# A change to a kernel

A Trainium2 kernel in Tile. Each change is traced through the code before it is run; then its result is given, and at the end why.

## The inputs

From the reference program:

~~~python
D_MODEL = 1024
BATCH = 1
SEQ = 512
DEPTH = 1
GLA_HEADS = 4
GLA_DK = 128
GLA_DV = 256
GLA_GATE_RANK = 16
GLA_GATE_NORM = 16.0
GLA_CHUNK = 64
SWA_HEADS = 16
SWA_KV_HEADS = 4
SWA_HEAD_DIM = 64
SWA_WINDOW = 128
SWA_BLOCK = 128
ROPE_THETA = 500000.0
ROPE_DIM = SWA_HEAD_DIM // 4
PEER_HEADS = 8
PEER_NKEYS = 128
PEER_EXPERTS = PEER_NKEYS * PEER_NKEYS
PEER_QDIM = 256
PEER_TOPK = 16
PEER_TOKEN_BLOCK = 128
NORM_EPS = 1e-6
GLA_KW = GLA_HEADS * GLA_DK
GLA_VW = GLA_HEADS * GLA_DV
SWA_QW = SWA_HEADS * SWA_HEAD_DIM
SWA_KVW = SWA_KV_HEADS * SWA_HEAD_DIM
IN_SPLITS = (GLA_KW, GLA_KW, GLA_VW, GLA_VW, GLA_GATE_RANK, SWA_QW, SWA_KVW, SWA_KVW, D_MODEL, D_MODEL)
IN_WIDTH = sum(IN_SPLITS)
IN_SPLIT_POINTS = tuple(int(v) for v in np.cumsum(IN_SPLITS)[:-1])
N_HEADS_A = 8
HEAD_DIM_A = 64
ROPE_DIM_A = HEAD_DIM_A // 4
NOPE_DIM_A = HEAD_DIM_A - ROPE_DIM_A
KV_RANK = 128
IDX_HEADS = 8
IDX_DIM = 32
IDX_ROPE_DIM = IDX_DIM // 4
TOPK_MAX = 256
N_HEADS_B = 8
def setup_inputs(seed=0):
    out = dict(first_inputs(seed))
    for name, value in second_inputs(seed + 1).items():
        if name != "x":
            out[name + "_2"] = value
    return out
def setup_inputs(seed=0):
    import zlib
    import numpy as np
    out = dict(_drawn_inputs(seed))
    spreads = {}
    factors = {'norm_mix_g': 3.385,
     'b_gk': 3.519,
     'gla_norm_g': 6.246,
     'q_norm_g': 8.0,
     'k_norm_g': 8.0,
     'attn_sinks': 64.0,
     'norm_ffn_g': 8.0,
     'w_peer_q': 3.375,
     'peer_sub_keys': 3.372,
     'peer_u': 3.667,
     'peer_v': 3.343,
     'g_mix_2': 3.458,
     'g_kv_2': 28.946,
     'g_out_a_2': 64.0,
     'g_out_b_2': 64.0,
     'g_ffn_2': 37.198}
    for name, (base, spread) in spreads.items():
        noise = np.random.default_rng([zlib.crc32(name.encode()), seed]).standard_normal(out[name].shape)
        drawn = base * np.exp(spread * noise) if base else spread * noise
        out[name] = jnp.asarray(drawn.astype(out[name].dtype))
    for name, factor in factors.items():
        out[name] = (out[name] * factor).astype(out[name].dtype)
    return out
~~~

## The kernel

This version passes the check below. Parts that the changes do not touch are left out, as marked.

~~~python
from contextlib import ExitStack
import numpy as np
import concourse.bass as bass
import concourse.tile as tile
from concourse import mybir
F32 = mybir.dt.float32
F32R = mybir.dt.float32r
F16 = mybir.dt.float16
I32 = mybir.dt.int32
U32 = mybir.dt.uint32
AF = mybir.ActivationFunctionType
ALU = mybir.AluOpType
# ... lines 13 to 15 left out
P = 128
T = 512
# ... lines 18 to 22 left out
TD = T - 32 * NSET
# ... lines 24 to 34 left out
        self.at, self.n, self.parts = {}, 0, []
# ... lines 36 to 38 left out
        self.at[name] = (self.n, a.shape[1])
# ... lines 40 to 60 left out
def layout(inp):
# ... lines 62 to 66 left out
    sp = np.cumsum([0, 512, 512, 1024, 1024, 16, 1024, 256, 256, 1024, 1024])
    s = {n: w[:, sp[i]:sp[i + 1]] for i, n in enumerate(
# ... lines 69 to 107 left out
    sp = np.cumsum([0, 512, 128, 16, 256, 32, 8, 512, 512, 512, 8])
    s = {n: w[:, sp[i]:sp[i + 1]] for i, n in enumerate(
# ... lines 110 to 112 left out
    pack = _zpad(np.concatenate([w[:, sp[1]:sp[6]], s["fb"]], 1), 512)
# ... lines 114 to 127 left out
    a["keys2"] = k2
    a["pu2"] = np.ascontiguousarray(f["peer_u_2"][0].reshape(P, P, KT, P).transpose(1, 3, 2, 0).reshape(P, P, 1024))
    a["pn2"] = f["peer_u_2"][0]
    a["pm2"] = f["peer_v_2"][0]
    a["pv2"] = _vunits(f["peer_v_2"][0])
    c2.add("b_ada", _col(f["b_ada_2"][0]))
    c2.add("g_mix", _col(f["g_mix_2"][0]))
    c2.add("g_ffn", _col(f["g_ffn_2"][0]))
    c2.add("g_final", _col(f["g_final_2"]))
    c2.add("g_out", np.concatenate([_col(f["g_out_a_2"][0]), _col(f["g_out_b_2"][0])], 1))
    a["g_kv"] = np.ascontiguousarray(np.broadcast_to(f["g_kv_2"], (P, P)))
    c2.add("b_forget", f["b_forget_2"])
    fr = [(500000.0 ** (-np.arange(0, n, 2, dtype=np.float32) / np.float32(n))).astype(np.float32) for n in (16, 8)]
    c2.add("freq", np.concatenate(fr)[None])
    k = np.arange(T)[None, :]
    a["causal"] = np.where(k <= 384 + i[:, None], 0.0, NEG).astype(np.float32)
    a["consts2"] = c2.array()
    c.at.update({"2" + n: v for n, v in c2.at.items()})
    return a, c.at
class Kern:
    def __init__(self, ctx, tc, ins, cat, outs, upto, dbg):
        self.ctx, self.tc, self.nc = ctx, tc, tc.nc
        self.ins, self.cat, self.outs, self.upto, self.dbg = ins, cat, outs, upto, dbg
        self.alt, self.alt2 = 0, 0
# ... lines 152 to 158 stand in the diff
    def wsplit(self, src, raw_p, hi_p, lo_p, lo_eng=None):
        nc = self.nc
        raw = raw_p.tile([P, 1024], F32, tag="wraw", name="wraw")
        nc.sync.dma_start(raw, src)
        hi = hi_p.tile([P, 1024], F32R, tag="whi", name="whi")
        nc.scalar.copy(hi, raw)
        lo = lo_p.tile([P, 1024], F32R, tag="wlo", name="wlo")
        if lo_eng is None:
            self.alt ^= 1
            lo_eng = nc.vector if self.alt else nc.gpsimd
        lo_eng.tensor_sub(lo, raw, hi.bitcast(F32))
        return hi, lo
    def stream(self, srcs):
        self.srcs, self.raws, self.units, self.bg = list(srcs), [], [], []
    def load(self):
        if self.srcs:
            raw = self.wr.tile([P, 1024], F32, tag="wraw", name="wraw")
            self.nc.sync.dma_start(raw, self.srcs.pop(0))
            self.raws.append(raw)
    def halve(self, lo_eng=None):
        if not self.raws:
            return
        raw = self.raws.pop(0)
        hi = self.wh.tile([P, 1024], F32R, tag="whi", name="whi")
# ... lines 183 to 187 left out
        else:
            if lo_eng is None:
# ... lines 190 to 195 left out
    def unit(self, lo_eng=None, ahead=True):
        if not self.units:
            self.halve(lo_eng)
        w = self.units.pop(0)
        if ahead and not self.units:
            self.halve(lo_eng)
        return w
    def back(self, n=1):
        for _ in range(n):
            while self.bg:
                try:
                    next(self.bg[0])
                    break
                except StopIteration:
                    self.bg.pop(0)
    def streamM(self, x, pss, done, n=512, lo_eng=None, each=None, first=0):
        for u in range(first, 4):
            hi, lo = self.unit(lo_eng)
            for i in range(4):
# ... lines 215 to 222 left out
                if each is not None:
                    each(u, i)
    def streamT(self, x, lo_eng=None):
        ps = self.pa()
        self.mmU(self.unit(lo_eng), x, ps)
        return ps
# ... lines 229 to 243 left out
    def projM(self, srcs, x, pss, n=512, mid=None, pre=None):
        for u in range(4):
            if u == 3 and mid is not None:
                mid()
            hi, lo = pre.pop(0) if pre else self.wsplit(srcs[u], self.wr, self.wh, self.wl)
# ... lines 249 to 264 left out
    def square(self, x, k, eng=None, s=slice(0, T), new=None):
# ... lines 266 to 275 left out
        else:
            q = (sq(k % 2) if new is None else new())[:, :s.stop - s.start]
            nc.scalar.activation(q, x[:, k, s], AF.Square)
            (eng or nc.gpsimd).tensor_add(self.ssq[:, s], self.ssq[:, s], q)
    def rms(self, tiles=range(4)):
# ... lines 281 to 294 left out
    def bcast(self, r, tiles=range(4)):
# ... lines 296 to 299 left out
    def boundary(self, made, norm, used, nk=KT):
        halves = range(0, 2), range(2, 4)
        def go(g, n=99):
            for _ in range(n):
                if next(g, self) is self:
                    break
        go(made(0))
        m = made(1)
# ... lines 308 to 325 left out
        for _ in range(KT):
# ... lines 327 to 331 left out
    def run(self):
# ... lines 333 to 342 left out
        mk = lambda name, bufs: ctx.enter_context(tc.tile_pool(name=name, bufs=bufs, reuse_waits="tile"))
        xp, self.nrm = mk("xT", 1), mk("nrm", 1)
# ... lines 345 to 358 left out
        with ExitStack() as es:
# ... lines 360 to 367 left out
            def finish(made):
                self.boundary(made, (gs[:, 0:8], sh1), self.first_halves(), 4)
# ... lines 370 to 390 left out
    def final(self, made):
        g = self.c("2g_final")
        def norm(rb, half):
            s = HALF[half]
# ... lines 395 to 400 left out
        for _ in made(0):
            pass
        m = made(1)
        next(m)
        r = self.rms(range(0, 2))
        next(m)
        next(m)
        n = norm(self.bcast(r, range(0, 2)), 0)
        next(n)
        for _ in m:
            pass
        self.rms(range(2, 4))
        for _ in n:
            pass
        for _ in norm(self.bcast(r, range(2, 4)), 1):
            pass
    def tmp(self):
        self.alt2 ^= 1
        return self.nrm.tile([P, T], F32, tag=f"sq{self.alt2}", name="tmp")
# ... lines 420 to 423 left out
    def norm_steps(self, g, shift, rb, half=None):
        V, S = self.nc.vector, self.nc.scalar
        s = slice(0, T) if half is None else HALF[half]
        t = None if half is None else self.nrm.tile([P, T], F32, tag=f"sq{half}", name="hb")
        hs = {}
        def scaled(k):
            hs[k] = self.nrm.tile([P, T], F32, tag=f"sq{k % 2}", name="h") if half is None else t[:, HALF[k % 2]]
            V.scalar_tensor_tensor(hs[k], self.xT[:, k, s], g[:, k:k + 1], rb[:, s], op0=ALU.mult, op1=ALU.mult)
        scaled(0)
        for k in range(KT):
            hi, lo = [x[:, k, s] for x in self.h]
            pool = half is not None and k in POOLK
            add = shift is not None
# ... lines 437 to 445 left out
            if add:
                V.scalar_tensor_tensor(lo, hs.pop(k), shift[:, k:k + 1], hi.bitcast(F32), op0=ALU.add,
                                       op1=ALU.subtract)
            else:
                (self.nc.gpsimd if pool else V).tensor_sub(lo, hs.pop(k), hi.bitcast(F32))
            yield
    def out_halves(self, ws, x, add, new):
        def made(half):
            s = HALF[half]
            for n in (6, 7):
# ... lines 456 to 462 left out
                if half:
# ... lines 464 to 470 left out
        return made
    def query_halves(self):
        self.pq = [self.pa(), self.pa()]
        ws = []
        def used(half):
            s = HALF[half]
            for n in range(2):
                if not half:
                    ws.append(self.units.pop(0))
                for k in range(KT):
# ... lines 481 to 483 left out
                    if (half, n, k) == (0, 0, 3):
                        self.halve("both")
                    yield
                if half:
# ... lines 488 to 491 left out
    def attn1(self):
        nc, tc, ins = self.nc, self.tc, self.ins
        V, S, G, PE = nc.vector, nc.scalar, nc.gpsimd, nc.tensor
# ... lines 495 to 502 left out
        with ExitStack() as es, tc.manual_schedule():
            mk = lambda name, bufs: es.enter_context(tc.tile_pool(name=name, bufs=bufs, reuse_waits="tile"))
# ... lines 505 to 509 left out
            gates = []
            def gate(pg, tag="ma"):
                th = self.tmp()
                S.activation(th, pg, AF.Tanh, scale=0.5)
                sg = two.tile([P, T], F32, tag=tag, name="sg")
                V.scalar_tensor_tensor(sg, th, 1.0, pg, op0=ALU.add, op1=ALU.mult)
                return sg
            with ExitStack() as e2:
                mk2 = lambda name, bufs: e2.enter_context(tc.tile_pool(name=name, bufs=bufs, reuse_waits="tile"))
# ... lines 519 to 528 left out
                with ExitStack() as e3:
                    mk3 = lambda name, bufs: e3.enter_context(tc.tile_pool(name=name, bufs=bufs, reuse_waits="tile"))
                    last = self.gla(h, gv, o_sb, mk3, s1, kx, qx, qT, kT, lambda: gates.append(gate(self.streamT(h, V))))
                self.swa(kx, qx, qT, kT, swabias, mk2, h, lambda *a: gates.append(gate(*a)), last,
                         lambda: gates.append(self.streamT(h, V)))
            big2 = mk("abig2", 1)
            big3 = mk("abig3", 1)
            oa = [big2.tile([P, KT, T], F32R, name=n) for n in ("oah", "oal")]
            ob = [big3.tile([P, KT, T], F32R, name=n) for n in ("obh", "obl")]
            mg = [big3.tile([P, KT, T], F32R, name=n) for n in ("mgh", "mgl")]
            gh = big2.tile([P, 2], F32, name="gh")
            V.tensor_scalar(gh, self.c("g_gla"), 0.5, None, op0=ALU.mult)
            for n in range(8):
                hd, e = n // 2, n % 2
                pt = self.pb()
                for i in range(4):
                    self.transpose(pt[:, i * P:(i + 1) * P], o_sb[:, hd, i, e * P:(e + 1) * P])
                sg = gates.pop(0) if n < 3 else gate(gates.pop(0))
                if n in (0, 2, 4, 6, 7):
                    gates.append(self.streamT(h, V))
                V.scalar_tensor_tensor(sg, pt, gh[:, e:e + 1], sg, op0=ALU.mult, op1=ALU.mult)
                self.split(sg, oa[0][:, n, :], oa[1][:, n, :], G)
                pt = self.pb()
                for i in range(4):
                    self.transpose(pt[:, i * P:(i + 1) * P], qx[:, i, n * P:(n + 1) * P])
                tt = two.tile([P, T], F32, tag="mb", name="obf")
                V.tensor_copy(tt, pt)
                self.split(tt, ob[0][:, n, :], ob[1][:, n, :], G)
                del sg, tt
            del qx
            ada = self.modulation(big.tile([P, 4, D], F32, tag="qx", name="ada"))
# ... lines 560 to 571 stand in the diff
                V.tensor_add(m[0], m[0], m[1])
                self.split(m[0], mg[0][:, n, :], mg[1][:, n, :])
                if n:
                    nc.sync.dma_start(xT[:, n, :], ins["xT"][:, n, :])
                    if n == 1:
                        nc.sync.dma_start(xT[:, 0, :], ins["xT"][:, 0, :])
            def add(n, po, s=slice(0, T)):
                V.scalar_tensor_tensor(xT[:, n, s], po, 0.5, xT[:, n, s], op0=ALU.mult, op1=ALU.add)
            angles = self.angles()
            for _ in ada:
                pass
            for n in range(6):
                po = self.streamT(mg, V)
                ws = n == 5 and [self.unit(V), self.unit(ahead=False)]
                add(n, po)
                self.square(xT, n)
                if n in (0, 1, 3):
                    next(angles)
            del po
            made = self.out_halves(ws, mg, add,
                                   lambda: two.tile([P, T], F32, tag="ma", name="sq"))
            self.boundary(made, (self.c("g_ffn"), None), self.query_halves())
    def modulation(self, t):
        nc, ins = self.nc, self.ins
        V, mod, gs = nc.vector, self.mod, self.gs
        sc1, sc2 = mod[:, 8:16], mod[:, 32:40]
        cb = t[:, 0, :]
        nc.sync.dma_start(cb, ins["cb"])
        def load(n):
            if n < 48:
                nc.sync.dma_start(t[:, 1 + n % 3, :], ins["wadaT"][n])
        for n in range(3):
            load(n)
        yield
        for hf in range(2):
            c, th = cb[:, hf * 512:hf * 512 + 512], self.tmp()
            nc.scalar.activation(th, c, AF.Tanh, scale=0.5)
            V.scalar_tensor_tensor(c, th, 1.0, c, op0=ALU.add, op1=ALU.mult)
            del th
        yield
        for n in range(48):
            w = t[:, 1 + n % 3, :]
            V.tensor_tensor_reduce(w, w, cb, 0.5, 0.0, ALU.mult, ALU.add, mod[:, n:n + 1])
            load(n + 3)
            yield
# ... lines 617 to 619 left out
    def first(self, h, gv):
        nc, tc, xT = self.nc, self.tc, self.xT
        V, S = nc.vector, nc.scalar
        g = self.c("g_mix")
        src = self.ins["xT"]
        with tc.tile_pool(name="xg", bufs=1, reuse_waits="tile") as xp:
# ... lines 626 to 633 left out
            for _ in range(5):
# ... lines 635 to 637 left out
            for k in range(KT):
                S.activation(xg[0][:, k, :], xT[:, k, :], AF.Copy, scale=g[:, k:k + 1])
# ... lines 640 to 644 left out
            def each(u, i):
                nonlocal r
                if r is None and u < 2:
                    self.square(xT, 4 * u + i, V)
                elif r is None and i == 1:
# ... lines 650 to 653 left out
            for b in range(2):
                pv = [self.pa() for _ in range(4)]
                def done(i):
                    d = gv[:, i, b * 512:(b + 1) * 512]
                    if i % 2:
                        S.activation(d, pv[i], AF.Copy, scale=r[:, i:i + 1])
# ... lines 660 to 664 left out
    def gla(self, h, gv, o_sb, mk, s1, kx, qx, qT, kT, gate):
        nc, tc, ins = self.nc, self.tc, self.ins
        V, S, G, PE = nc.vector, nc.scalar, nc.gpsimd, nc.tensor
# ... lines 668 to 676 left out
        for a in atts:
            G.memset(a, 0.0)
        w = [t.rearrange("p (k n) -> p k n", n=P) for t in self.unit(ahead=False)]
        V.tensor_copy(w[0][:, :, 16:32], w[1][:, :, 16:32].bitcast(F32))
        self.halve()
        pg = self.pa()
        for k in range(KT):
            for n in range(2):
                PE.matmul(pg[:32, :], w[0][:, k, :32], h[n][:, k, :], start=(k == n == 0), stop=(k == KT - 1 and n == 1))
        glr = one.tile([32, T], F32, name="glr")
        S.copy(glr, pg[:32, :])
        del w, pg
# ... lines 689 to 691 left out
        def gates(hd):
# ... lines 693 to 697 left out
            S.activation(bs[hd], bs[hd], AF.Exp, scale=-1.0)
            V.tensor_scalar(zs[hd], zs[hd], 0.0, None, op0=ALU.min)
        def decays(hd):
            z, b = zs[hd], bs[hd]
            S.activation(b, b, AF.Ln, bias=self.ones[:, 0:1])
            G.tensor_sub(z, z, b)
        def project(n, bg=0):
            pp = self.streamT(h, V)
            self.back(bg)
            t = two.tile([P, T], F32, tag=n, name=n)
            S.activation(t, pp, AF.Copy, scale=1.0 if n == "k" else 128.0 ** -0.5)
            return t
        def exps(hd):
# ... lines 711 to 717 left out
            S.activation(d2, d2, AF.Exp, scale=1.0 / 16)
            S.activation(qe, ke, AF.Exp, scale=1.0 / 16)
            S.activation(ke, ke, AF.Exp, scale=-1.0 / 16)
            S.activation(b, b, AF.Exp, scale=1.0 / 16)
# ... lines 722 to 741 left out
        def outputs(hd, q, att, kend):
# ... lines 743 to 751 left out
            for i in range(4):
# ... lines 753 to 760 left out
                for c in range(2):
                    n = 2 * i + c
                    nxt = update(n + 1) if n < 6 else None
                    if st is not None:
                        PE.matmul(po[c * 64:(c + 1) * 64, :256], q[:, n * 64:(n + 1) * 64], st,
                                  start=False, stop=True)
                    if n < 7:
                        ns = two.tile([P, 256], F32, tag="st", name="st")
                        if st is None:
# ... lines 770 to 782 left out
        def decay():
            for hd in range(4):
                gates(hd)
# ... lines 786 to 793 left out
        for b in range(3):
            pv = [self.pa() for _ in range(4)]
# ... lines 796 to 825 left out
    def swa_rope(self, kx, qx, one):
        nc, ins = self.nc, self.ins
        V, S, G = nc.vector, nc.scalar, nc.gpsimd
        tabs = {}
        for n in ("q", "k"):
            g = self.c("gr" + n)
            for t, (half, cs) in enumerate(((0, "cos"), (1, "sin"), (1, "cos"), (0, "sin"))):
                tt = one.tile([P, 4, 8], F32, name=f"rt{n}{t}")
                G.tensor_mul(tt, self.c(cs).rearrange("p (a b) -> p a b", b=8),
                             g[:, None, half * 8:half * 8 + 8].to_broadcast([P, 4, 8]))
                tabs[n, t] = tt
        ss = one.tile([P, 4, 20], F32, name="ss")
        def norm_rope(n, nh, i, si):
# ... lines 839 to 844 left out
            for t, src in enumerate((x1, x2, x2, x1)):
                rr = r4[:, t, :nh, :]
                G.tensor_mul(rr, src, tabs[n, t][:, i:i + 1, :].to_broadcast([P, nh, 8]))
                r.append(rr)
            G.tensor_sub(x1, r[0], r[1])
            G.tensor_add(x2, r[2], r[3])
# ... lines 851 to 869 left out
    def features(self, kx, qx, qT, kT, i):
        V, S = self.nc.vector, self.nc.scalar
# ... lines 872 to 874 left out
        for q in range(2):
# ... lines 876 to 878 left out
            S.activation(qT[:, q * 4:q * 4 + 4, ts], pt.rearrange("p (a b) -> p a b", b=P), AF.Copy,
                         scale=self.c("gcq"))
# ... lines 881 to 884 left out
    def swa(self, kx, qx, qT, kT, swabias, mk, h, gate, first, later):
        nc, tc, ins = self.nc, self.tc, self.ins
        V, S, G, PE = nc.vector, nc.scalar, nc.gpsimd, nc.tensor
# ... lines 888 to 892 left out
        def scores(i, g):
# ... lines 894 to 898 left out
            pss = [self.pa() for _ in range(2)]
# ... lines 900 to 920 left out
        def flip(i, g, pr, den, mx):
# ... lines 922 to 924 left out
            for b in range(2 if i else 1):
# ... lines 926 to 928 left out
                tt = two.tile([P, 4, P], F32, tag=f"pT{b}", name="pT")
                if b:
                    put.append((tt.rearrange("p a b -> p (a b)"), pt))
                else:
                    V.tensor_copy(tt.rearrange("p a b -> p (a b)"), pt)
                pT.append(tt)
# ... lines 935 to 946 left out
        for n in range(18):
            i, g = n // 4, n % 4
            nxt = (i, g) + scores(i, g) if n < 16 else None
            if n == 0:
                pg = self.streamT(h, V)
            if n == 16:
                later()
            if nxt is not None:
                nxt = (i, g) + exps(*nxt)
            c = a[:2] + flip(*a) if a is not None else None
            while put:
                S.copy(*put.pop(0))
            if n == 0:
                self.features(kx, qx, qT, kT, 2)
                gate(pg)
                del pg
            elif n == 1:
                first()
                gate(self.streamT(h, V), "mb")
            elif n == 4:
                self.features(kx, qx, qT, kT, 3)
            if b is not None:
# ... lines 969 to 972 left out
        V = self.nc.vector
        for s, w, v, x in lists:
            V.max(v[:, 0:8], s)
        for s, w, v, x in lists:
            V.max_index(x[:, 0:8], v[:, 0:8], s)
        for s, w, v, x in lists:
            V.match_replace(w, v[:, 0:8], s, -3.0e38)
        for s, w, v, x in lists:
            V.max(v[:, 8:16], w)
        for s, w, v, x in lists:
            V.max_index(x[:, 8:16], v[:, 8:16], w)
    def select(self, i, sv, si, sp, sp2, out, later, force):
        nc = self.nc
        V, S, G, PE = nc.vector, nc.scalar, nc.gpsimd, nc.tensor
        yield 0
        cand = self.nrm.tile([P, 8, NCAND], F32, tag="ssq", name="cand")
        v1, v2 = sv[:, :, 0, :], sv[:, :, 1, :]
        runs = [(0, 1), (1, 1), (2, 1), (3, 1), (4, 1), (5, 3), (8, 8)]
        for a, m in runs:
            n = CAND[a]
            o = cand[:, :, OFF[a]:OFF[a] + m * n].rearrange("p h (a b) -> p h a b", b=n)
            V.tensor_tensor(o, v1[:, :, a:a + m, None].to_broadcast([P, 8, m, n]),
                            v2[:, :, None, 0:n].to_broadcast([P, 8, m, n]), op=ALU.add)
# ... lines 996 to 1004 stand in the diff
        V.tensor_tensor(gate, best, best[:, :, 0:1].to_broadcast([P, 8, 16]), op=ALU.subtract)
        sm = sp.tile([P, 8], F32, tag="sm", name="sm")
        yield 0.2
        def exps():
            S.activation(gate, gate, AF.Exp)
            S.activation(sm[:, 0:1], self.ones[:, 0:1], AF.Gelu)
        exp = later(exps, None)
        p16 = sp.tile([P, 8, 16], F16, tag="p16", name="p16")
        V.tensor_copy(p16, pos)
        ix = sp.tile([P, 8, 2, 16], F16, tag="ix", name="ix")
        V.tensor_copy(ix, si)
        dl = sp.tile([P, 8, 16], F16, tag="dl", name="dl")
        V.tensor_copy(dl[:, :, 0:1], ix[:, :, 0, 0:1])
        V.tensor_tensor(dl[:, :, 1:16], ix[:, :, 0, 1:16], ix[:, :, 0, 0:15], op=ALU.subtract)
        B4 = [P, 8, 16, 16]
        t1 = sp.tile([P, 16, 16, 16], F16, tag="t1", name="t1")
# ... lines 1021 to 1029 stand in the diff
        i1 = sp.tile([P, 8, 16], F32, tag="i1", name="i1")
        i2 = sp.tile([P, 8, 16], F32, tag="i2", name="i2")
        jr = sp.tile([P, 8, 16], F16, tag="jr", name="jr")
        V.tensor_add(i1, t1[:, 0:8, 0, :], t1[:, 0:8, 1, :])
        V.tensor_add(jr, t1[:, 8:16, 0, :], t1[:, 8:16, 1, :])
# ... lines 1035 to 1045 stand in the diff
        V.tensor_tensor(gate, gate, sm[:, :, None].to_broadcast([P, 8, 16]), op=ALU.mult)
        yield 0.8
        if i == 3 and NSET:
            e = sp.tile([P, 8, 16], F32, tag="e", name="e")
            V.scalar_tensor_tensor(e, i1, 128.0, i2, op0=ALU.mult, op1=ALU.add)
            V.tensor_copy(both[:, 1, :].bitcast(I32), e.rearrange("p a b -> p (a b)"))
            def move(n, kq):
                r = slice(P - 32 * (NSET - n), P - 32 * (NSET - n) + 32)
                ks = slice(kq * 32, kq * 32 + 32)
                nc.sync.dma_start(self.gset[n][ks, :, :], both[r, :, ks])
            self.moves = [lambda n=n, kq=kq: move(n, kq) for n in range(NSET) for kq in range(4)]
        def turn():
            pt = self.pb()
            for n, src in enumerate((i1, i2, gate)):
                self.transpose(pt[:, n * P:(n + 1) * P], src.rearrange("p a b -> p (a b)"))
            s = slice(i * P, (i + 1) * P)
            i1T, i2T, ghi, glo = out
            S.copy(i1T[:, s], pt[:, 0:P])
            S.copy(i2T[:, s], pt[:, P:2 * P])
            S.activation(ghi[:, s], pt[:, 2 * P:3 * P], AF.Copy, scale=32768.0)
# ... lines 1066 to 1072 stand in the diff
        i1T, i2T, ghi, glo = [t[:, t0:t0 + 16].rearrange("p (q f) -> p q f", f=2)[:, :, None, :] for t in sel]
        o1 = sp.tile(B4, F16, tag="o1", name="o1")
# ... lines 1075 to 1096 stand in the diff
        steps, starts = [], []
        for n in range(NSET):
            t0 = TD + 32 * n
            st = {}
            def start(k, what, n=n, t0=t0, st=st):
                if k == 0 and what == 0:
                    st["ht"] = gw.tile([P, D], F32, tag="ht", name="ht")
                    st["hd"] = gw.tile([P, 32], F32, tag="hd", name="hd")
                if what == 0:
                    hr = st["hr"] = gw.tile([P, 4, 32], F32, tag=f"hr{k % 2}", name="hr")
                    hs = [h[j][:, k, None, t0:t0 + 32].bitcast(F32).to_broadcast([P, 4, 32]) for j in range(2)]
                    (V if n else G).tensor_tensor(hr, hs[0], hs[1], op=ALU.add)
                else:
                    def turn(hr=st.pop("hr"), ht=st["ht"]):
                        pt = self.bank()
                        self.transpose(pt[:, :P], hr.rearrange("p a b -> p (a b)"))
                        S.copy(ht[:, k * P:(k + 1) * P], pt[:, :P])
                    self.soon(turn)
            starts.append(start)
            def issue(tab, j, n=n, st=st):
                u = gb.tile([P, D], F32, tag="gr", name="gr")
                G.indirect_dma_start(out=u, out_offset=None, in_=tab,
                                     in_offset=bass.IndirectOffsetOnAxis(ap=self.gset[n][:, 1, j:j + 1].bitcast(I32), axis=0))
                st["u", tab is vn, j] = u
            def ustep(j, n=n, st=st):
                if j == 0:
                    self.flush_later()
                u = st.pop(("u", False, j))
# ... lines 1125 to 1128 left out
            def vstep(j, n=n, t0=t0, st=st):
                v = st.pop(("u", True, j))
# ... lines 1131 to 1138 left out
                if j == 31:
                    def fin():
# ... lines 1141 to 1144 left out
                        upd_t(self.xT[:, :, t0:t0 + 32], po[:, :KT * 32].rearrange("p (a b) -> p a b", b=32))
# ... lines 1146 to 1149 left out
    def peer(self, h, nq, scores, keys_src, pu, un, pv, vn, upd, upd_t, nm, finish, side=None):
        nc, tc = self.nc, self.tc
        V, S, G, PE = nc.vector, nc.scalar, nc.gpsimd, nc.tensor
        NA = len(self.ahead)
# ... lines 1154 to 1157 left out
        with ExitStack() as es:
            mk = lambda name, bufs, e=es: e.enter_context(tc.tile_pool(name=name + nm, bufs=bufs, reuse_waits="tile"))
# ... lines 1160 to 1163 left out
                self.gset = [gw.tile([P, 2, 32], F32, name=f"gset{n}") for n in range(NSET)]
                steps, prep = self.gather_steps(h, un, vn, gw, gb, upd_t)
            with ExitStack() as e2, tc.manual_schedule():
                uahead = self.choose(h, hd, nq, scores, keys_src, pu, hscr, gscr, steps, prep, gelp, lambda n, b: mk(n, b, e2))
            vr, vh, vl, wp, gp, hp = [mk(n, b) for n, b in (("vr", 3), ("vh", 8), ("vl", 8), ("ww", 8), ("gg", 2),
                                                                ("hb", 4))]
            with tc.manual_schedule():
                self.main_loop(hd, pu, pv, upd, steps, side, finish, gscr, hscr, uahead, (gelp, vr, vh, vl, wp, gp, hp))
    def choose(self, h, hd, nq, scores, keys_src, pu, hscr, gscr, steps, prep, gelp, mk2):
        nc = self.nc
        V, S, G, PE = nc.vector, nc.scalar, nc.gpsimd, nc.tensor
        NA = len(self.ahead)
        cst = mk2("selc", 1)
        self.bank, self.soon, self.flush_later = self.pb, lambda f: f(), lambda: None
        self.offM = cst.tile([P, 16, 16], F16, name="offM")
        self.offD = cst.tile([P, 16, 16], F16, name="offD")
        self.iotaJ = cst.tile([P, 16, 16], F16, name="iotaJ")
        self.iotaM = cst.tile([P, P, 2], F16, name="iotaM")
        sel = [cst.tile([P, T], F16, name=n) for n in ("i1T", "i2T", "ghi", "glo")]
        sv = [cst.tile([P, 8, 2, 16], F32, name=f"sv{i}") for i in range(4)]
        si = [cst.tile([P, 8, 2, 16], U32, name=f"si{i}") for i in range(4)]
        sp, sp2, stp = mk2("sel1", 1), mk2("sel2", 2), mk2("stg", 2)
        keys = stp.tile(keys_src.shape, F32, tag="stage", name="keys")
# ... lines 1187 to 1196 stand in the diff
            S.activation(gel, ph[:, :TD], AF.Gelu)
            nc.sync.dma_start(hscr[ahead // 4, :, ahead % 4, :], gel)
            for f in self.moves[:2]:
# ... lines 1200 to 1206 stand in the diff
        def force(w):
            while w in waiting:
                fill(waiting[0][0])
                flush(True)
        def flush(now=False):
            nonlocal tp
            while waiting and (now or waiting[0][0] <= tp):
                t, f, cost = waiting.pop(0)
                f()
                tp = max(t, tp) + (cost or 0.0)
                now = False
        def fill(t):
            while tp < t and ahead < NA - self.ua_end:
                uahead()
                flush()
        per = nq // 4
        def best(j, qall, keys):
            nonlocal tp, tv
            for i in range(4):
                ps = self.pb()
                scores(j, [qall[:, n, :] for n in range(per)], i, ps, keys)
                w = self.nrm.tile([P, 4, P], F32, tag=f"sq{i % 2}", name="sw")
                hp = [(2 * j + m // 2, m % 2) for m in range(4)]
                self.topk16(*[(ps[:, m * P:(m + 1) * P], w[:, m, :], sv[i][:, hh, p, :], si[i][:, hh, p, :])
                              for m, (hh, p) in enumerate(hp)])
                del w
                tp += 0.9
                tv = max(tv, tp) + 4.1
        qall = None
        for j in range(4):
            for n in range(per):
                for f in prep[0:1]:
                    f()
                pq = self.pq.pop(0) if self.pq else self.streamT(h, G)
                tp += 5.2
                for f in prep[1:2]:
                    f()
                prep = prep[2:]
                if n == 0:
# ... lines 1246 to 1259 stand in the diff
            V.tensor_copy(t, self.c(n)[:, :, None].to_broadcast([P, 16, 16]))
        V.tensor_copy(self.iotaM, self.c("iota128")[:, :, None].to_broadcast([P, P, 2]))
        turns = {}
        def pick(i):
            for cost in self.select(i, sv[i], si[i], sp, sp2, sel, later, force):
                if isinstance(cost, tuple):
                    turns[i] = cost
                else:
                    yield cost
            if i == 0:
                for f in self.moves:
                    f()
                self.moves = []
                self.n_issued = min(3, len(steps))
                for st in steps[:3]:
                    st[0]()
        def maps(i):
            force(turns.pop(i))
            old = []
            for g in range(4 * i, min(4 * i + 4, NTG)):
                stage = stp.tile([P, P, 32], F32, tag="stage", name="stage")
# ... lines 1281 to 1288 stand in the diff
                            nc.sync.dma_start(gscr[:, :, g, :, :].rearrange("g p i t -> p g i t"),
                                              stage.rearrange("p (g i) t -> p g i t", i=4))
                    old.append(later(dense, 1.9))
                    del oh, dense
                del stage
        for f, i in ((pick, 3), (pick, 0), (maps, 3), (pick, 1), (maps, 0), (pick, 2), (maps, 1), (maps, 2)):
# ... lines 1295 to 1301 stand in the diff
            force(waiting[0])
        while ahead < NA - self.ua_last:
            uahead()
        return uahead
    def main_loop(self, h, pu, pv, upd, steps, start_next, finish, gscr, hscr, uahead, pools):
        nc = self.nc
        V, S, G, PE = nc.vector, nc.scalar, nc.gpsimd, nc.tensor
        ahead, late = self.ahead, self.late
        NA = len(ahead)
        NC = 128
        gelp, vr, vh, vl, wp, gp, hp = pools
        uraw, uhi, us, vraw, vs, gts, hbs, ws = {}, {}, {}, {}, {}, {}, {}, {}
        res = {}
        ubank, obank = [self.pb(), self.pb()], [self.pb(), self.pb()]
        def turn(banks):
            banks.append(banks.pop(0))
            return banks[-1]
        def products(d, g, po, t, first, last, **kw):
            for c in range(4):
                sl = slice(d % 4 * P, (d % 4 + 1) * P)
                hi, lo = vs[g, d // 4, c]
                self.mm3(po[:, t], (hi[:, sl], lo[:, sl]), [w[:, t] for w in ws[g * 4 + c]], first and c == 0,
                         last and c == 3, **kw)
# ... lines 1325 to 1332 left out
        def low_u(c):
            if c in late[1:]:
                hi, raw = uhi.pop(c), uraw.pop(c)
# ... lines 1336 to 1349 left out
        def low_v(u):
            if 0 <= u < NC:
                raw = vraw.pop(u)
# ... lines 1353 to 1357 left out
        def load_g(c):
# ... lines 1359 to 1362 left out
            if c in ahead:
                t, n = hp.tile([P, TD], F32, tag="hb", name="hb"), ahead.index(c)
# ... lines 1365 to 1367 left out
        def flush_later():
            while later:
                later.pop(0)()
        self.bank, self.soon, self.flush_later = lambda: turn(ubank), later.append, flush_later
        weights, sums = [], []
        def weigh():
            while weights:
                c, gel, wh = weights.pop()
# ... lines 1376 to 1378 left out
        def add():
            while sums:
                d, po = sums.pop()
                upd(d, po[:, :TD])
        cost = [0.65 if s in ahead else 2 for s in range(NC)]
        nst, acc, quota = len(steps), 0, []
        for s in range(NC):
            acc += cost[s]
            quota.append(min(nst, acc * nst // (sum(cost) - 16)))
        ni, nd = self.n_issued, 0
        def gathered(n):
            nonlocal nd
# ... lines 1391 to 1396 left out
        for s in range(NC + 4):
# ... lines 1398 to 1410 left out
            if s in late:
                ph = turn(ubank)
                self.mmU(us.pop(s), h, ph[:, :TD])
# ... lines 1414 to 1416 left out
            elif s in ahead:
                gel = hbs.pop(s)
            if s < self.ua_last:
                uahead(V)
                if s == self.ua_last - 1:
                    us[late[0]] = self.units.pop(0)
                    uraw.update({c: self.raws.pop(0) for c in late[1:3]})
# ... lines 1424 to 1433 left out
            if s == NC and start_next is not None:
                start_next()
            gv = s // 4 - 1
            if 0 <= gv and s < NC + 2:
                for d in PAIRS[s % 4]:
# ... lines 1439 to 1443 left out
                    if s >= NC:
                        upd(d, po[:, :TD])
                        self.square(self.xT, d)
                        res.pop(d, None)
# ... lines 1448 to 1453 left out
        def made(half):
            t = HALF[0] if not half else slice(256, TD)
            for d in range(4, KT):
                keep = d in RES
                po = res[d] if keep else self.pb()
                products(d, NC // 4 - 1, po, t, not keep, True, skip_group_check=keep and half == 1)
                if half:
                    res.pop(d, None)
                upd(d, po[:, t], t)
                self.square(self.xT, d, s=HALF[half],
# ... lines 1464 to 1466 left out
        finish(made)
    def angles(self):
        nc = self.nc
        V, S = nc.vector, nc.scalar
# ... lines 1471 to 1495 left out
    def rope(self, x, half, cos, sin, pool):
        G = self.nc.gpsimd
        n = x.shape[2]
        x1, x2 = x[:, :, :, 0:half], x[:, :, :, half:2 * half]
        r = []
        r4 = pool.tile([P, 4, 4, 8, 8], F32, tag="pr", name="rr")
        for t, (src, cs) in enumerate(((x1, cos), (x2, sin), (x2, cos), (x1, sin))):
            rr = r4[:, t, :, :n, :half]
            G.tensor_mul(rr, src, cs[:, :, None, :].to_broadcast([P, 4, n, half]))
            r.append(rr)
        G.tensor_sub(x1, r[0], r[1])
        G.tensor_add(x2, r[2], r[3])
    def attn2_start(self):
# ... lines 1509 to 1512 left out
        for _ in range(3):
# ... lines 1514 to 1516 left out
    def first_outputs(self, x):
# ... lines 1518 to 1521 left out
        for half, ks in ((1, range(KT)), (0, range(4, KT))):
            for n in range(2):
                ps, w = self.parts[n]
                for k in ks:
                    c, s = slice(k * P, (k + 1) * P), HALF[half]
                    self.mm3(ps[:, s], (w[0][:, c], w[1][:, c]), (x[0][:, k, s], x[1][:, k, s]), k == ks[0],
                             half == 1 and k == KT - 1)
# ... lines 1529 to 1531 left out
    def finish_output(self, x):
        ps, w = self.parts.pop(0)
# ... lines 1534 to 1540 left out
    def first_halves(self):
        self.pq = [self.pa() for _ in range(4)]
        n = FIRST
        def used(half):
            for u in range(2):
                hi, lo = self.units[u]
                for kk in range(2):
                    k = 2 * u + kk
                    s = slice(kk * 512, kk * 512 + n)
                    for i in range(2 * half, 2 * half + 2):
# ... lines 1551 to 1553 left out
                if half:
# ... lines 1555 to 1558 left out
            if half:
                self.units = self.units[2:]
        return used
    def attn2(self, gate, gs2, sh2):
        nc, tc, ins = self.nc, self.tc, self.ins
        V, S, G, PE = nc.vector, nc.scalar, nc.gpsimd, nc.tensor
        xT = self.xT
        with ExitStack() as es, tc.manual_schedule():
            mk = lambda name, bufs: es.enter_context(tc.tile_pool(name=name, bufs=bufs, reuse_waits="tile"))
# ... lines 1568 to 1583 left out
            def project(dst, w, tick, first=0):
                pv = self.pq if first else [self.pa() for _ in range(4)]
# ... lines 1586 to 1605 left out
            def latents():
# ... lines 1607 to 1612 left out
                G.memset(krd, 0.0)
# ... lines 1614 to 1616 left out
                S.activation(iw, iw, AF.Exp, scale=-1.0)
# ... lines 1618 to 1635 left out
            def index():
                yield from latents()
# ... lines 1638 to 1647 left out
                for i in (3, 2, 1):
                    nk = (i + 1) * P
                    t = iqd.pop(i)
# ... lines 1651 to 1662 left out
                    for hd in range(8):
# ... lines 1664 to 1666 left out
                        S.activation(rl[:, :nk], ps[:, :nk], AF.Relu, scale=32.0 ** -0.5)
# ... lines 1668 to 1673 left out
                yield from best(3)
# ... lines 1675 to 1714 left out
            for j in range(4):
                for dst in (qbT, kbT):
                    pp = self.streamT(h, G)
# ... lines 1718 to 1731 left out
            def halves(i):
# ... lines 1733 to 1736 left out
                G.memset(t[:, :, 3, :], 0.0)
                V.tensor_sub(t[:, :, 1, :], q, t[:, :, 0, :])
                dq[i] = t
            def queries(i):
                qrd = dq.pop(i)
# ... lines 1742 to 1790 left out
            def flip(kind, i, q, pr, den):
                V.reciprocal(den, den)
                pts = []
                for b in range(i + 1):
# ... lines 1795 to 1797 left out
                    tt = ptp.tile([P, 4, P], F32, tag="pT", name="pT")
                    if b % 2:
                        put.append((tt.rearrange("p a b -> p (a b)"), pt))
                    else:
                        V.tensor_copy(tt.rearrange("p a b -> p (a b)"), pt)
                    pts.append(tt)
# ... lines 1804 to 1851 left out
            prep = [[] for _ in order]
            for n, (kind, i, q) in enumerate(order):
                if kind and not q:
                    for f, m in ((halves, 4), (queries, 2), (latent_queries, 1)):
                        if n > 3 or f is not halves:
# ... lines 1857 to 1860 left out
            def filler(n, m):
                for _ in range(sched.get(n - len(order), (0, 0, 0))[m]):
                    next(fill, None)
            halves(3)
            for n in range(len(order) + 3):
# ... lines 1866 to 1872 left out
                if c is not None:
# ... lines 1874 to 1877 left out
                if b is not None:
                    r = outputs(*b)
                    if r is not None:
# ... lines 1881 to 1885 left out
                if nxt is not None:
                    nxt = u + exps(*nxt)
                if a is not None:
                    b = a[:3] + flip(*a)
                filler(n, 2)
                while put:
                    S.copy(*put.pop(0))
                a = nxt
                next(slow, None)
                posts = [g for g in posts if next(g, True) is None]
            del nxt, a, b, c
            while posts:
                posts = [g for g in posts if next(g, True) is None]
                n += 1
                filler(n, 0)
            for _ in fill:
                pass
# ... lines 1903 to 1906 left out
            for n in range(6):
                po = self.finish_output(h) if n < 2 else self.streamT(h, V)
                ws = n == 5 and [self.unit(V), self.unit(ahead=False)]
# ... lines 1910 to 1912 left out
            made = self.out_halves(ws, h, add,
                                   lambda: two.tile([P, T], F32, tag="ol", name="sq"))
            self.boundary(made, (gs2, sh2), self.query_halves())
# ... lines 1916 to 1918 left out
def kernel(**inputs):
    import concourse.bacc as bacc
    from concourse.bass_utils import run_bass_kernel_spmd
# ... lines 1922 to 1933 left out
~~~

## The check

Each version is built for the chip and then run in the instruction-level simulator with its race detector on. The run must end, and the outputs must be finite and agree with the reference within bounds. A version can fail by a data race, a semaphore race, a deadlock, NaN or inf, wrong values, a read of memory that it has not written, or a refusal by the build. The simulator fills memory that was never written with NaN and refuses most reads of bytes that still belong to an earlier tile. Tile gives a tile its slot at its first write; tiles of one tag take their slots in the order in which the code first writes them, while other ready work may be reordered; a deadlock over slots is found when the kernel is built.

## Change 1, to the kernel above

~~~diff
--- before.py
+++ after.py
@@ -152,7 +152,7 @@
         self.ahead = [c for c in range(P) if c // 4 % 2 == 0 and c < 112]
         self.late = [c for c in range(P) if c not in self.ahead]
         self.ua_last = 4
-        self.ua_end, self.behind = 6, 4
+        self.ua_end, self.behind = 6, 0.5
     def dump(self, name, t):
         if name in self.dbg:
             self.nc.sync.dma_start(self.dbg[name], t)
@@ -560,12 +560,13 @@
             for n in range(KT):
                 m = []
                 for o, nm in ((oa, "a"), (ob, "b")):
-                    for _ in range(3):
-                        next(ada, None)
-                    pg = gates.pop() if gates else self.streamT(h)
+                    pg = gates.pop() if gates else self.streamT(h, V)
+                    next(ada, None)
                     th = self.nrm.tile([P, T], F32, tag=f"sq{len(m)}", name="th")
                     S.activation(th, pg, AF.Tanh, scale=0.5)
-                    py = self.streamT(o)
+                    py = self.streamT(o, V)
+                    next(ada, None)
+                    next(ada, None)
                     mm = two.tile([P, T], F32, tag="m" + nm, name="m")
                     V.scalar_tensor_tensor(mm, th, 1.0, py, op0=ALU.add, op1=ALU.mult)
                     m.append(mm)
@@ -996,9 +997,10 @@
         best = sp.tile([P, 8, 16], F32, tag="best", name="best")
         pos = sp.tile([P, 8, 16], U32, tag="pos", name="pos")
         work = self.nrm.tile([P, 8, NCAND], F32, tag="sq0", name="work")
+        yield 1.6
         for hd in range(0, 8, 2):
             self.topk16(*[(cand[:, n, :], work[:, n, :], best[:, n, :], pos[:, n, :]) for n in (hd, hd + 1)])
-            yield 1.4
+            yield 1.6
         del cand, work
         both = sp.tile([P, 2, P], F32, tag="gate3" if i == 3 else "gate", name="gate")
         gate = both[:, 0, :].rearrange("p (a b) -> p a b", b=16)
@@ -1021,9 +1023,10 @@
         ge = sp.tile(B4, F16, tag="ge", name="ge")
         V.tensor_tensor(ge, p16[:, :, None, :].to_broadcast(B4), self.offM[:, None, :, :].to_broadcast(B4),
                         op=ALU.is_ge)
+        yield 2.2
         V.tensor_tensor(t1[:, 0:8], ge, dl[:, :, :, None].to_broadcast(B4), op=ALU.mult)
         V.tensor_tensor(t1[:, 8:16], ge, self.offD[:, None, :, :].to_broadcast(B4), op=ALU.mult)
-        yield 5.5
+        yield 3.4
         for w in (8, 4, 2):
             V.tensor_add(t1[:, :, 0:w, :], t1[:, :, 0:w, :], t1[:, :, w:2 * w, :])
         yield 2.4
@@ -1035,11 +1038,12 @@
         V.tensor_tensor(jr, p16, jr, op=ALU.subtract)
         V.tensor_tensor(ge, jr[:, :, None, :].to_broadcast(B4), self.iotaJ[:, None, :, :].to_broadcast(B4),
                         op=ALU.is_equal)
+        yield 2.3
         V.tensor_tensor(ge, ge, ix[:, :, 1, :, None].to_broadcast(B4), op=ALU.mult)
         for w in (8, 4, 2):
             V.tensor_add(ge[:, :, 0:w, :], ge[:, :, 0:w, :], ge[:, :, w:2 * w, :])
         V.tensor_add(i2, ge[:, :, 0, :], ge[:, :, 1, :])
-        yield 5.8
+        yield 4.0
         force(exp)
         V.tensor_reduce(sm, gate, axis=AX.X, op=ALU.add)
         V.reciprocal(sm, sm)
@@ -1066,7 +1070,7 @@
             V.scalar_tensor_tensor(glo[:, s], pt[:, 2 * P:3 * P], 32768.0, ghi[:, s], op0=ALU.mult, op1=ALU.subtract)
         if i * P < TD:
             yield later(turn, 0.6)
-    def one_hots(self, t0, sel, sp, sp2):
+    def one_hots(self, t0, sel, sp, sp2, made):
         V = self.nc.vector
         B4 = [P, 8, P, 2]
         io = self.iotaM[:, None, :, :].to_broadcast(B4)
@@ -1075,22 +1079,23 @@
         ah, al, o2 = [sp2.tile(B4, F16, tag=n, name=n) for n in ("ah", "al", "o2")]
         V.tensor_tensor(o1, io, i1T.to_broadcast(B4), op=ALU.is_equal)
         V.tensor_tensor(ah, o1, ghi.to_broadcast(B4), op=ALU.mult)
+        yield 2.4
         V.tensor_tensor(al, o1, glo.to_broadcast(B4), op=ALU.mult)
         V.tensor_tensor(o2, io, i2T.to_broadcast(B4), op=ALU.is_equal)
-        return ah, al, o2
+        yield 2.3
+        made += [ah, al, o2]
     def gate_map(self, oh, stage, half):
         S, PE = self.nc.scalar, self.nc.tensor
         ah, al, o2 = oh
         for q in range(4):
             pg = self.pb()
             for f in range(4):
-                o = pg[:, f * P:(f + 1) * P]
+                o = pg.rearrange("p (i f) -> p i f", f=4)[:, :, f]
                 n, m = 2 * q + f // 2, f % 2
                 PE.matmul(o, ah[:, n, :, m], o2[:, n, :, m], start=True, stop=False)
                 PE.matmul(o, al[:, n, :, m], o2[:, n, :, m], start=False, stop=True)
             tt = half * 16 + q * 4
-            S.activation(stage[:, :, tt:tt + 4].rearrange("p i f -> p f i"),
-                         pg.rearrange("p (f i) -> p f i", f=4), AF.Copy, scale=2.0 ** -15)
+            S.activation(stage[:, :, tt:tt + 4], pg.rearrange("p (i f) -> p i f", f=4), AF.Copy, scale=2.0 ** -15)
     def gather_steps(self, h, un, vn, gw, gb, upd_t):
         nc = self.nc
         V, S, G, PE = nc.vector, nc.scalar, nc.gpsimd, nc.tensor
@@ -1187,10 +1192,12 @@
         nc.sync.dma_start(keys, keys_src)
         self.srcs += [pu[c] for c in (self.ahead + self.late[:3])[3 if nq == 8 else 0:]]
         ahead, tv, tp, waiting, self.moves = 0, 0.0, 0.0, [], []
-        def uahead(eng=G):
-            nonlocal ahead, tp
+        def uahead(eng=V):
+            nonlocal ahead, tp, tv
             ph = self.pa()
             self.mmU(self.unit(eng), hd, ph[:, :TD])
+            if eng is V:
+                tv += 1.15
             if waiting and waiting[0][2] is None and waiting[0][0] <= tp + 4:
                 waiting.pop(0)[1]()
             gel = gelp.tile([P, TD], F32, tag="gel", name="gel")
@@ -1200,7 +1207,7 @@
                 f()
             self.moves = self.moves[2:]
             ahead += 1
-            tp += 4.6
+            tp += 4.2
         def later(f, cost=0.0):
             waiting.append((tv, f, cost))
             return waiting[-1]
@@ -1246,14 +1253,14 @@
                     if qall is not None:
                         best(j - 1, qall, keys)
                         if per == 2:
-                            uahead()
+                            uahead(G)
                     qall = None
                     qall = sp.tile([P, per, T], F32, tag="ge" if per == 2 and j % 2 else "t1", name="q")
                 S.copy(qall[:, n, :], pq)
                 del pq
         for f in prep:
             f()
-        uahead()
+        uahead(G)
         best(3, qall, keys)
         del qall, keys
         for t, n in ((self.offM, "off"), (self.offD, "offd"), (self.iotaJ, "iota16")):
@@ -1281,8 +1288,8 @@
                 for half in range(2):
                     if len(old) > 1:
                         force(old.pop(0))
-                    oh = self.one_hots(g * 32 + half * 16, sel, sp, sp2)
-                    yield 4.6
+                    oh = []
+                    yield from self.one_hots(g * 32 + half * 16, sel, sp, sp2, oh)
                     def dense(oh=oh, stage=stage, half=half, g=g):
                         self.gate_map(oh, stage, half)
                         if half:
@@ -1295,7 +1302,7 @@
             if f is maps and i * P >= TD:
                 continue
             for cost in f(i):
-                tv += cost * 1.1
+                tv += cost * 1.05
                 fill(tv - self.behind)
                 flush()
         while waiting:
~~~

### Trace

1. Hunks in order.
- `behind` goes from 4 to 0.5; it only feeds `fill(tv - self.behind)`.
- `attn1` merge loop: `streamT` gets `V`. The three `next(ada, None)` calls before `pg` become one after `pg` and two after `py`. It touches pool `nrm` tags `sq0`/`sq1`, pool `two` tags `ma`/`mb`, and the `qx`-tagged ada tile.
- `select`: extra yields and new costs; tags `sq0`, `t1`, `ge`.
- `one_hots` becomes a generator filling `made`; tags `ah`, `al`, `o2`.
- `gate_map`: the PSUM output is now interleaved with step 4, and the evacuation follows.
- `uahead` defaults to `V`, adds 1.15 to `tv`, and `tp` steps by 4.2. Two calls name `G`.
- `maps` uses `oh = []` and `yield from`. The factor 1.1 becomes 1.05.

2. Merge loop, first trip, n = 0, o = oa. `ada = self.modulation(...)` is created on the line before the loop, so nothing has advanced it. New order:
- `pg = gates.pop() if gates else self.streamT(h, V)`.
- `next(ada, None)`, the first tick: DMA of `cb`, three weight loads, first `yield`.
- `th = self.nrm.tile([P, T], F32, tag=f"sq{len(m)}", ...)`. `m` is empty, so the tag is `sq0`. `S.activation(th, pg, AF.Tanh, scale=0.5)` is its first write and takes the slot.
- `py = self.streamT(o, V)`.
- `next(ada, None)`, the second tick: the `for hf in range(2)` block of `modulation`.
- `next(ada, None)`, the third tick: the first `tensor_tensor_reduce`.
- `V.scalar_tensor_tensor(mm, th, 1.0, py, ...)`, the only reader of `th`.

3. What does the second tick allocate? It runs `c, th = ..., self.tmp()` twice. `tmp` does `self.alt2 ^= 1` and returns `self.nrm.tile([P, T], F32, tag=f"sq{self.alt2}", ...)`. Two consecutive calls give one `sq0` and one `sq1`, whatever `alt2` was. So one of the two asks for `sq0` while the merge loop's `th` sits there, written but not read.

4. Does `sq0` have a second slot? `xp, self.nrm = mk("xT", 1), mk("nrm", 1)` gives the pool one buffer per tag. There is no second slot.

5. The wait chain, with M = the merge loop's `th` and N = the `sq0` tile of the tick:
- ScalarE: `nc.scalar.activation(th, c, AF.Tanh, scale=0.5)` is the first write of N. It needs M's slot, so it waits for the VectorE read of M, the `mm` instruction.
- VectorE: `V.scalar_tensor_tensor(c, th, 1.0, c, ...)` reads N, so it waits for that ScalarE write. It is coded before `mm`.
- VectorE: the third tick's `tensor_tensor_reduce` reads `cb`, also before `mm`.
- VectorE: `mm` comes last and frees M.
The Trainium skill states that VectorE and ScalarE queues are strict FIFO. In code order VectorE waits at the read of N, N's write waits for `mm`, and `mm` sits behind in VectorE's own queue. That is a cycle.

6. Could a scheduler move `mm` forward? Its inputs are M and `py`, neither of which depends on the tick, so a free scheduler could. But the region is opened with `with ExitStack() as es, tc.manual_schedule():`, by whose name the written order stands. Nothing printed lifts it here.

7. Did the earlier order avoid this? There all three ticks ran before `th` was allocated. Both tick tiles were written and read inside the tick, and `sq0` was free again before M. The hazard therefore belongs to the moved calls. Later trips tick only the 48-step loop, which uses `t`, `cb` and `mod` and no `nrm` tile, so only the first trip is affected.

8. `gate_map`: do the interleaved groups harm each other? For f = 0 the columns are 0, 4, ..., 508; for f = 3 they are 3, ..., 511, all within 512 fp32, one bank. The skill's PSUM page says `first_mm` clears bits of the whole bank but not data. Each pair start/stop finishes before the next f starts, so f = 1's start clears only bits no later matmul needs. The read as `[P, 128, 4]` matches `stage[:, :, tt:tt + 4]`. The step costs speed only.

9. `one_hots`: `made += [ah, al, o2]` mutates the caller's list, and `dense(oh=oh)` is defined after the `yield from`, so unpacking three items works. `nonlocal ahead, tp, tv` names variables bound in `choose`.

10. Pacing: `NA` is 56, so `fill` stops at 50. With 4.2 per unit and 1.15 fed back to `tv`, the cap is likely reached before `maps(1)` ends. Two `dense` calls may then be pending when `maps(2)` starts with `old = []`, both holding `ah` slots of a two-buffer pool. PE can run those calls without later VectorE work, so no engine cycle follows from it, though it is a second slot risk of the same kind.

11. `select` yields: `work` (`sq0`) is first written in `topk16`, and the printed `uahead` lines touch `wh`, `gelp` and PSUM rather than `nrm`. Part of `halve` is left out. Nothing visible fails there.

12. Weighing: the `sq0` cycle needs no timing coincidence. It occurs on the first merge trip, in code that precedes the expert phase, and with a single slot. The pacing risk is weaker and comes later in the code. The forecast is a slot deadlock, most likely reported when the kernel is built.

Verdict before the run: it deadlocks (chance of passing: 12 in 100).

### Result

The version deadlocked.

~~~text
DeadlockException: Deadlock detected!
Tile tmp_3023 (needed by I-3024, InstActivation from kernel.py::609) is waiting for a slot of tag 'sq0' of pool 'nrm' (bufs=1); all of that tag's slots are held by th_2987.
If the tiles on a line above must be live at the same time, raise bufs= for their tag or give some of them another tag.
  line 1936, in kernel: with tile.TileContext(nc) as tc:
~~~

## Trying a fix

Steps 2 to 5 of the trace found this fault. In the message, `th_2987`, holder of `sq0` in `nrm` (bufs=1), is the merge loop's `th`; `tmp_3023`, needed by I-3024 at line 609, is the tick's `self.tmp()` tile, written by the Tanh. The two setup stages of `modulation` must finish before the first `th`.

~~~diff
--- before.py
+++ after.py
@@ -558,4 +558,6 @@
             del qx
             ada = self.modulation(big.tile([P, 4, D], F32, tag="qx", name="ada"))
+            next(ada)
+            next(ada)
             for n in range(KT):
                 m = []
~~~

Both `tmp` tiles are now written and read before any merge `th` exists. The 48 calls in the merge loop then meet exactly the 48 weight steps, which allocate nothing from `nrm`, and `for _ in ada` ends the generator. The spread placement of the ticks stays. The remaining risk is a second fault in the expert phase, where new pacing can leave two `dense` calls pending; its PE work appears free of later VectorE work, so passing is likely. Chance of passing: 82 in 100.

The patched version passed the check.

The run confirms that the reported deadlock is gone and that no second fault stops the check; the patched version was not run on a chip. The patch cures the fault. It gives up running the two setup ticks inside the first trip, where the first stood before `py = self.streamT(o, V)` and the second after it. "must finish before the first `th`" is too strong: the first tick takes no `nrm` tile, and the second may run wherever no `th` awaits its reader, such as the top of trip n = 1.

## Why change 1 failed

The deciding rule, in code and message, is one buffer per tag, freed only after the last access to its tile. A request for the tag coded between a tile's write and that reader closes a ring when the reader's own queue waits for it. That the written order binds VectorE is likely; no printed line defines `manual_schedule`. The original kernel was protected because all three ticks preceded `th`.

On a chip. The build stops while the instructions are being ordered, so no program exists and nothing reaches a chip.

The trace in hindsight. The forecast was right, by the real cause. Steps 2 to 5 decided it and hold.

Step 6 took the meaning of `manual_schedule` from its name, and step 10 guessed at the pacing. Step 11 noted that part of `halve` is left out. The patched version keeps the `gate_map`, `one_hots`, `select` and pacing edits, so the doubts of steps 8, 10 and 11 did not fail the check there.

To carry over. When generator ticks are moved between a tile's write and its last read, list what each tick allocates, helpers such as `tmp()` included. Check whether a request can find every slot of its tag held by tiles whose last access, in some queue, waits behind work that needs that request.
